# A change to a kernel

A Trainium2 kernel in Tile. Each change is traced through the code before it is run; then its result is given, and at the end why.

## The inputs

From the reference program:

~~~python
D_MODEL = 1024
BATCH = 1
SEQ = 2048
DEPTH = 1
DEC_BATCH = 8
DEC_SEQ = 8
PAST_LEN = 4096
PAGE_SIZE = 128
ATT_HEADS = 8
ATT_KV_HEADS = 2
ATT_GROUP = ATT_HEADS // ATT_KV_HEADS
ATT_HEAD_DIM = 64
ATT_WIDTH = ATT_HEADS * ATT_HEAD_DIM
KV_WIDTH = ATT_KV_HEADS * ATT_HEAD_DIM
WINDOW = 128
ATT_BLOCK = 128
ROPE_THETA = 10000.0
GLA_HEADS = 4
GLA_WIDTH = D_MODEL // 2
GLA_DV = GLA_WIDTH // GLA_HEADS
GLA_KEY_WIDTH = GLA_WIDTH // 2
GLA_DK = GLA_KEY_WIDTH // GLA_HEADS
GLA_GATE_RANK = 16
GLA_GATE_TAU = 16.0
GLA_CHUNK = 16
EPS = 1e-6
NEG = -1e30
IN_COLS = 2 * ATT_WIDTH + 2 * KV_WIDTH + 2 * GLA_KEY_WIDTH + 2 * GLA_WIDTH + GLA_GATE_RANK + 2 * D_MODEL
kernel_name = "hybrid_swa_sink_gla_parallel_adaln_step"
_drawn_inputs = setup_inputs
def setup_inputs(seed: int = 0) -> dict:
    key = jax.random.key(seed)
    ks = jax.random.split(key, 24)
    f32 = jnp.float32
    win = min(WINDOW, PAST_LEN)
    def nrm(k, shape, s=1.0):
        return jax.random.normal(k, shape, f32) * s
    return {
        'x_prompt': nrm(ks[0], (BATCH, SEQ, D_MODEL)),
        'x_sample': nrm(ks[1], (DEC_BATCH, DEC_SEQ, D_MODEL)),
        'cache_win_k': nrm(ks[2], (DEPTH, DEC_BATCH, win, ATT_KV_HEADS, ATT_HEAD_DIM)),
        'cache_win_v': nrm(ks[3], (DEPTH, DEC_BATCH, win, ATT_KV_HEADS, ATT_HEAD_DIM)),
        'state_gla': nrm(ks[4], (DEPTH, DEC_BATCH, GLA_HEADS, GLA_DK, GLA_DV)),
        'c_prompt': nrm(ks[5], (BATCH, D_MODEL)),
        'c_sample': nrm(ks[6], (DEC_BATCH, D_MODEL)),
        'norm_g': 1.0 + nrm(ks[7], (DEPTH, D_MODEL), 0.02),
        'w_ada': nrm(ks[8], (DEPTH, D_MODEL, 3 * D_MODEL), D_MODEL ** -0.5),
        'b_ada': nrm(ks[9], (DEPTH, 3 * D_MODEL), 0.02),
        'w_in': nrm(ks[10], (DEPTH, D_MODEL, IN_COLS), D_MODEL ** -0.5),
        'q_norm_g': 1.0 + nrm(ks[11], (DEPTH, ATT_HEAD_DIM), 0.02),
        'k_norm_g': 1.0 + nrm(ks[12], (DEPTH, ATT_HEAD_DIM), 0.02),
        'attn_sinks': nrm(ks[13], (DEPTH, ATT_HEADS), 0.5),
        'w_gla_gate': nrm(ks[14], (DEPTH, GLA_GATE_RANK, GLA_KEY_WIDTH), GLA_GATE_RANK ** -0.5),
        'b_gla_gate': nrm(ks[15], (DEPTH, GLA_KEY_WIDTH), 0.02),
        'gla_norm_g': 1.0 + nrm(ks[16], (DEPTH, GLA_DV), 0.02),
        'w_branch_att': nrm(ks[17], (DEPTH, ATT_WIDTH, D_MODEL), ATT_WIDTH ** -0.5),
        'w_branch_gla': nrm(ks[18], (DEPTH, GLA_WIDTH, D_MODEL), GLA_WIDTH ** -0.5),
        'w_out': nrm(ks[19], (DEPTH, D_MODEL, D_MODEL), D_MODEL ** -0.5),
    }
def setup_inputs(seed=0):
    import zlib
    import numpy as np
    out = dict(_drawn_inputs(seed))
    spreads = {}
    factors = {'q_norm_g': 200.0,
     'k_norm_g': 26.575,
     'attn_sinks': 200.0,
     'b_gla_gate': 4.985,
     'gla_norm_g': 61.586}
    for name, (base, spread) in spreads.items():
        noise = np.random.default_rng([zlib.crc32(name.encode()), seed]).standard_normal(out[name].shape)
        drawn = base * np.exp(spread * noise) if base else spread * noise
        out[name] = __import__('jax').numpy.asarray(drawn.astype(out[name].dtype))
    for name, factor in factors.items():
        out[name] = (out[name] * factor).astype(out[name].dtype)
    return out
~~~

## The kernel

This version passes the check below. Parts that the changes do not touch are left out, as marked.

~~~python
from contextlib import ExitStack
import numpy as np
import concourse.bass as bass
import concourse.tile as tile
from concourse import mybir
F32 = mybir.dt.float32
F32R = mybir.dt.float32r
I32 = mybir.dt.int32
AF = mybir.ActivationFunctionType
ALU = mybir.AluOpType
AX = mybir.AxisListType
PSUM = bass.MemoryType.PSUM
DRAM = bass.MemoryType.DRAM
P = 128
D = 1024
NC = 8
NPT = 16
ST = 64
EPS = 1e-6
NEG = -1e30
NQK = 640
NA1 = 784
def f(ap):
    return ap.bitcast(F32)
class K:
    def __init__(self, tc, ins, outs):
        self.tc = tc
        self.nc = tc.nc
        self.i = ins
        self.o = outs
def mm3(nc, out, lh, rh, first, last):
    (l0, l1), (r0, r1) = lh, rh
    nc.tensor.matmul(out, l0, r0, start=first, stop=False)
    nc.tensor.matmul(out, l0, r1, start=False, stop=False)
    nc.tensor.matmul(out, l1, r0, start=False, stop=last)
def prologue(k, cp):
    nc, I = k.nc, k.i
    k.cT = cp.tile([P, NC, 32], F32, tag="cT", name="cT")
    nc.sync.dma_start(k.cT, I["cT"])
    k.ident = cp.tile([P, P], F32, tag="ident", name="ident")
    nc.sync.dma_start(k.ident, I["ident"])
    k.bT = cp.tile([P, 2, NC], F32, tag="bT", name="bT")
    nc.sync.dma_start(k.bT, I["b_adaT"])
    k.sel9 = cp.tile([P, 9], F32, tag="sel9", name="sel9")
    nc.sync.dma_start(k.sel9, I["sel9"])
    k.ng = cp.tile([P, NC], F32, tag="ng", name="ng")
    nc.sync.dma_start(k.ng, I["norm_gT"])
    k.mhalf = cp.tile([P, 16], F32, tag="mhalf", name="mhalf")
    nc.gpsimd.memset(k.mhalf, -0.5)
    k.A = cp.tile([P, NC, 9], F32, tag="A", name="A")
    k.B = cp.tile([P, NC, 9], F32, tag="B", name="B")
    e = cp.tile([P, NC, 32], F32, tag="e", name="e")
# ... lines 53 to 56 left out
def c_rows(k, sp, pp, w, name):
    nc = k.nc
    n = int(np.prod(w[0].shape[1:]))
    ps = pp.tile([P, 512], F32, tag="pt", name=name)
    for d in range(NC):
        r = slice(d % 4 * 32, d % 4 * 32 + 32)
        nc.tensor.matmul(ps[r, :n], k.cT[:, d, :], w[d], start=(d < 4), stop=(d >= 4),
                         tile_position=(0, r.start), skip_group_check=True)
    m = sp.tile([P, 512], F32, tag="crows", name="s" + name, bufs=2)
    nc.vector.tensor_copy(m[:, :n], ps[:, :n])
    return m
def modulation(k, sp, pp, midway):
    nc = k.nc
    w = [sp.tile([P, NC, 2, P], F32, tag=f"wada{j}", name=f"wada{j}") for j in range(NC)]
    w1 = [sp.tile([P, NA1], F32, tag=f"w1_{j}", name=f"w1_{j}") for j in range(NC)]
    for j in range(NC):
        if j == NC // 2:
            midway()
        nc.sync.dma_start(w[j], k.i["w_ada"][j])
        nc.sync.dma_start(w1[j], k.i["w_a1"][:, j, :])
    m = [None] * NC
    for j in range(NC + 1):
        if j < NC:
            m[j] = c_rows(k, sp, pp, [w[j][:, d] for d in range(NC)], f"mod{j}")
        if j > 0:
            d = j - 1
            ps = pp.tile([P, 2, 9], F32, tag="pt", name=f"modT{d}")
            for u in range(2):
                nc.tensor.matmul(ps[:, u, :], m[d][:, u * P:(u + 1) * P], k.sel9, start=True, stop=True)
            nc.vector.tensor_scalar(k.B[:, d, :], ps[:, 0, :], k.bT[:, 0, d:d + 1], None, op0=ALU.add)
            nc.vector.tensor_scalar(k.A[:, d, :], ps[:, 1, :], k.bT[:, 1, d:d + 1], 1.0, op0=ALU.add, op1=ALU.add)
            nc.vector.tensor_scalar(k.A[:, d, :], k.A[:, d, :], k.ng[:, d:d + 1], None, op0=ALU.mult)
            yield d, w1[d]
def rstd_small(k, pool, ssq, T, n, name, tag):
    nc = k.nc
    w = ssq.shape[-1]
    r = pool.tile([P, w], F32, tag=tag, name=name, bufs=4)
    nc.gpsimd.tensor_scalar(r[:T], ssq[:T], 1.0 / n, EPS, op0=ALU.mult, op1=ALU.add)
    nc.gpsimd.tensor_tensor(r[:T], r[:T], k.mhalf[:T, :w], op=ALU.pow)
    return r
def phase_a1(k, cp, dp):
    tc, nc, I, O = k.tc, k.nc, k.i, k.o
    k.h_dram = {}
    k.oa_dram = {}
    with ExitStack() as es:
        wp = es.enter_context(tc.tile_pool(name="a1w", bufs=1))
        xp = es.enter_context(tc.tile_pool(name="a1x", bufs=2))
        ps_f = es.enter_context(tc.tile_pool(name="a1pf", bufs=1, space=PSUM))
        ps_d = es.enter_context(tc.tile_pool(name="a1pd", bufs=2, space=PSUM))
        ps_s = es.enter_context(tc.tile_pool(name="a1ps", bufs=2, space=PSUM))
        ps_o = es.enter_context(tc.tile_pool(name="a1po", bufs=1, space=PSUM))
        ps_t = es.enter_context(tc.tile_pool(name="a1pt", bufs=2, space=PSUM))
        whi = wp.tile([P, NC, NA1], F32R, tag="whi", name="whi")
        wlo = wp.tile([P, NC, NA1], F32R, tag="wlo", name="wlo")
        cw = es.enter_context(tc.tile_pool(name="a1c", bufs=1))
        ctx = {}
        def load(i):
            T = P if i < NPT else ST
            c = ctx[i] = {"T": T}
            c["x"] = xp.tile([P, D], F32, tag="x", name=f"x{i}", bufs=3)
            nc.sync.dma_start(c["x"][:T], I["x_prompt"][i * P:(i + 1) * P, :] if i < NPT else I["x_sample"])
        load(k.tiles[0])
        load(k.tiles[1])
        with tc.tile_pool(name="a1m", bufs=1) as mp:
            for d, w in modulation(k, mp, ps_t, lambda: load(k.tiles[2])):
                nc.scalar.copy(whi[:, d, :], w)
                nc.vector.tensor_tensor(wlo[:, d, :], w, f(whi[:, d, :]), op=ALU.subtract)
        sp = es.enter_context(tc.tile_pool(name="a1s", bufs=2, reuse_waits="tile"))
        trig = cw.tile([P, 17, 2, 64], F32, tag="trig", name="trig")
        nc.sync.dma_start(trig, I["trig"])
        gq = cw.tile([P, 2, 2, 64], F32, tag="gq", name="gq")
        nc.sync.dma_start(gq, I["qk_g"])
        ck = es.enter_context(tc.tile_pool(name="a1k", bufs=1))
        sink = ck.tile([P, 8], F32, tag="sink", name="sink")
        nc.sync.dma_start(sink, I["sinks"])
        nc.gpsimd.tensor_scalar(sink, sink, 8.0, None, op0=ALU.mult)
        band = ck.tile([P, 2, P], F32, tag="band", name="band")
        nc.sync.dma_start(band, I["band"])
        band2 = ck.tile([P, 2, P], F32, tag="band2", name="band2")
        nc.sync.dma_start(band2[:, 0, :], I["band"][:, 1, :])
        nc.sync.dma_start(band2[:, 1, :], I["band"][:, 0, :])
        kThi = ck.tile([P, 3, P], F32R, tag="kThi", name="kThi")
        kTlo = ck.tile([P, 3, P], F32R, tag="kTlo", name="kTlo")
        def front(i):
            c = ctx[i]
            T, x = c["T"], c["x"]
            early = i in k.tiles[:2]
            xn = xp.tile([P, D], F32, tag="xh", name=f"xn{i}", bufs=4)
            ssq = xp.tile([P, 1], F32, tag="ssq", name=f"ssq{i}")
            nc.scalar.activation(xn[:T], x[:T], AF.Square, accum_out=ssq[:T])
            rs = rstd_small(k, xp, ssq, T, D, f"rs{i}", "rs")
            nc.gpsimd.tensor_scalar(xn[:T], x[:T], rs[:T, 0:1], 1.0, op0=ALU.mult, op1=ALU.mult)
            h = xp.tile([P, NC, P], F32, tag="xh", name=f"h{i}", bufs=4)
            for g in range(2):
                pt = ps_f.tile([P, 4, P], F32, tag="pf", name=f"pt{i}_{g}")
                for j in range(4):
                    d = g * 4 + j
                    nc.tensor.transpose(pt[:, j, :T], xn[:T, d * P:(d + 1) * P], k.ident[:T, :T])
                if early:
                    nc.vector.tensor_copy(h[:, g * 4:g * 4 + 4, :], pt)
                elif i < NPT:
                    for j in range(4):
                        d = g * 4 + j
                        nc.scalar.activation(h[:, d, :], pt[:, j, :], AF.Identity,
                                             bias=k.B[:, d, 0:1], scale=k.A[:, d, 0:1])
                else:
                    hv = h[:, g * 4:g * 4 + 4, :T].rearrange("p d (b t) -> p d b t", b=8)
                    Ab = k.A[:, g * 4:g * 4 + 4, 1:9].unsqueeze(3).to_broadcast((P, 4, 8, 8))
                    Bb = k.B[:, g * 4:g * 4 + 4, 1:9].unsqueeze(3).to_broadcast((P, 4, 8, 8))
                    nc.vector.tensor_tensor(hv, pt[:, :, :T].rearrange("p d (b t) -> p d b t", b=8), Ab, op=ALU.mult)
                    nc.vector.tensor_tensor(hv, hv, Bb, op=ALU.add)
            hs = xp.tile([P, 2, NC, P], F32R, tag="hs", name=f"hs{i}")
            for d in range(NC if early else 1):
                ds = slice(d, d + 1) if early else slice(0, NC)
                if early:
                    nc.scalar.activation(h[:, d, :], h[:, d, :], AF.Identity, bias=k.B[:, d, 0:1], scale=k.A[:, d, 0:1])
                nc.vector.tensor_copy(hs[:, 0, ds, :T], h[:, ds, :T])
                nc.vector.tensor_tensor(hs[:, 1, ds, :T], h[:, ds, :T], f(hs[:, 0, ds, :T]), op=ALU.subtract)
            hd = dp.tile([P, 2, NC, T], F32R, tag=f"hd{i}", name=f"hd{i}")
            nc.sync.dma_start(f(hd), f(hs[:, :, :, :T]))
            k.h_dram[i] = hd
            c["hs"] = hs
        def dense(i):
            c = ctx[i]
            T, hs = c["T"], c["hs"]
            raw = sp.tile([P, NA1], F32, tag="raw", name=f"raw{i}", bufs=2)
            rg = ((0, 512), (512, NA1))
            early = k.tiles.index(i)
            pool, tag = (ps_s, "sc") if early == 1 else (ps_d, "pd")
            pd = [pool.tile([P, 512], F32, tag=tag, name=f"pd{i}_{lo}") for lo, _ in rg]
            steps = [(d, u) for u in range(2) for d in range(NC)]
            if early < 2:
                steps.sort()
            for d, u in steps:
                lo, hi = rg[u]
                for n, (a, b) in enumerate(((0, 0), (0, 1), (1, 0))):
                    nc.tensor.matmul(pd[u][:T, :hi - lo], hs[:, a, d, :T], (whi, wlo)[b][:, d, lo:hi],
                                     start=(d == 0 and n == 0), stop=(d == NC - 1 and n == 2))
            for u, (lo, hi) in enumerate(rg):
                nc.scalar.copy(raw[:T, lo:hi], pd[u][:T, :hi - lo])
            c["raw"] = raw
        def rope(i):
            c = ctx[i]
            T, raw = c["T"], c["raw"]
            sq = sp.tile([P, NQK], F32, tag="sq", name=f"sq{i}", bufs=1)
            nc.scalar.activation(sq[:T], raw[:T, 0:NQK], AF.Square)
            ss = sp.tile([P, 10], F32, tag="ss", name=f"ss{i}")
            nc.vector.reduce_sum(ss[:T], sq[:T].rearrange("p (h d) -> p h d", d=64), axis=AX.X)
            rq = rstd_small(k, sp, ss, T, 64, f"rq{i}", "rq")
            qk = raw[:, 0:NQK].rearrange("p (h d) -> p h d", d=64)
            n0 = 8 if i < NPT else 0
            nc.vector.tensor_tensor(qk[:T, n0:10], qk[:T, n0:10],
                                    rq[:T, n0:10].unsqueeze(2).to_broadcast((T, 10 - n0, 64)), op=ALU.mult)
            v = sp.tile([P, P], F32, tag="v", name=f"v{i}", bufs=6)
            nc.scalar.copy(v[:T], raw[:T, NQK:NQK + P])
            nc.scalar.copy(k.lr[:T, i, 0:16], raw[:T, NQK + P:NA1])
            tab = sp.tile([P, 2, 2, 64], F32, tag="tab", name=f"tab{i}")
            for u in range(2):
                nc.gpsimd.tensor_tensor(tab[:T, u], trig[:T, i], gq[:T, u], op=ALU.mult)
            r1 = sp.tile([P, 10, 64], F32, tag="r1", name=f"r1{i}")
            r2 = sp.tile([P, 10, 64], F32, tag="r2", name=f"r2{i}")
# ... lines 218 to 225 left out
            rq_ = sp.tile([P, 4, 2, 64], F32, tag="rq_", name=f"rq_{i}", bufs=3)
            rk = sp.tile([P, 2, 64], F32, tag="rk", name=f"rk{i}", bufs=3)
# ... lines 228 to 234 left out
        def split_t(i, c, pt, dst_hi, dst_lo, src):
            nc.scalar.copy(dst_hi, src)
            nc.vector.tensor_tensor(dst_lo, src, f(dst_hi), op=ALU.subtract)
        def softmax(i, sm, mx, n, sk, w, rq):
            nm = sp.tile([P, n], F32, tag="nm", name=f"nm{i}")
            es_ = sp.tile([P, n], F32, tag="es", name=f"es{i}")
            dn = sp.tile([P, n], F32, tag="dn", name=f"dn{i}")
            if rq is not None:
                nc.vector.tensor_tensor(mx, mx, rq, op=ALU.mult)
                rs = sp.tile([P, n], F32, tag="rs8", name=f"rs8{i}")
# ... lines 245 to 257 left out
        def attna(i):
# ... lines 259 to 261 left out
            pq = ps_s.tile([P, 4, P], F32, tag="sc", name=f"pq{i}")
            for j in range(4):
                nc.tensor.transpose(pq[:, j, :], q[:, j].rearrange("p a d -> p (a d)"), k.ident)
            qT = sp.tile([P, 2, 4, P], F32R, tag="qT", name=f"qT{i}")
            split_t(i, c, pq, qT[:, 0], qT[:, 1], pq)
            pk = ps_s.tile([P, 4, P], F32, tag="sc", name=f"pk{i}")
# ... lines 268 to 277 left out
            sm = sp.tile([P, 8, 2 * P], F32, tag="sm", name=f"sm{i}", bufs=3)
            mx = sp.tile([P, 8], F32, tag="mx", name=f"mx{i}")
            for g in range(2):
                scs = [ps_s.tile([P, 2, 2 * P], F32, tag="sc", name=f"sc{i}_{g}_{u}") for u in range(2)]
# ... lines 282 to 295 left out
        def attnb(i):
            c, cprev = ctx[i], ctx.get(i - 1)
            sm, order = c["sm"], c["order"]
            nk = len(order)
            po = ps_o.tile([P, 4, P], F32, tag="po", name=f"po{i}")
            pT = sp.tile([P, 2, 8, P], F32, tag="pT", name=f"pT{i}", bufs=1)
            for n, s in enumerate(order):
                for g in range(2):
                    pt = ps_t.tile([P, 4, P], F32, tag="pt", name=f"pp{i}_{n}_{g}")
                    for j in range(4):
                        nc.tensor.transpose(pt[:, j, :], sm[:, g * 4 + j, n * P:(n + 1) * P], k.ident)
                    (nc.scalar.copy if g else nc.vector.tensor_copy)(pT[:, n, g * 4:g * 4 + 4, :], pt)
            for n, s in enumerate(order):
                vv = (cprev if s == 0 else c)["v"]
                for kv in range(2):
                    nc.tensor.matmul(po[kv * 64:kv * 64 + 64], vv[:, kv * 64:kv * 64 + 64], pT[:, n, kv * 4:kv * 4 + 4, :],
                                     start=(n == 0), stop=(n == nk - 1), skip_group_check=True)
            oT = sp.tile([P, 4, P], F32, tag="oT", name=f"oT{i}")
            nc.scalar.copy(oT, po)
            od = dp.tile([P, 4, P], F32, tag=f"od{i}", name=f"od{i}")
            nc.sync.dma_start(od, oT)
            k.oa_dram[i] = od
        def attn_sample():
# ... lines 319 to 321 left out
            W = P + ST
# ... lines 323 to 327 left out
            pq = ps_t.tile([P, 4, P], F32, tag="pt", name="spq")
            for g in range(4):
                nc.tensor.transpose(pq[:, g, :T], q[:T, g].rearrange("p a d -> p (a d)"), k.ident[:T, :T])
            qT = sp.tile([P, 8, 4, 8], F32, tag="sqT", name="sqT", bufs=1)
            nc.scalar.copy(qT, pq[:, :, :T].rearrange("p g (b t) -> p b g t", b=8))
            kvc = sp.tile([P, 2, 8, P], F32, tag="sm", name="skvc", bufs=3)
# ... lines 334 to 336 left out
            msk = sp.tile([P, 2, W], F32, tag="smk", name="smk", bufs=1)
            nc.sync.dma_start(msk, I["smask"])
            ssk = sp.tile([P, 2, 2], F32, tag="ssk", name="ssk", bufs=1)
            nc.sync.dma_start(ssk, I["ssinks"])
            nc.gpsimd.tensor_scalar(ssk, ssk, 8.0, None, op0=ALU.mult)
            kT = sp.tile([P, 8, W], F32, tag="skT", name="skT", bufs=1)
            for g in range(2):
                pt = ps_t.tile([P, 4, P], F32, tag="pt", name=f"spk{g}")
# ... lines 345 to 347 left out
            pt = ps_t.tile([P, 4, P], F32, tag="pt", name="spkn")
            nc.tensor.transpose(pt[:, 0, :T], kk[:T].rearrange("p a d -> p (a d)"), k.ident[:T, :T])
            nc.vector.tensor_copy(kT[:, :, P:W], pt[:, 0:1, :T].to_broadcast((P, 8, T)))
            sm = sp.tile([P, 4, W], F32, tag="sm", name="ssm", bufs=3)
            mx = sp.tile([P, 4], F32, tag="mx", name="smx")
            for bg in range(2):
                for kv in range(2):
                    sc = ps_s.tile([P, 2, 2 * P], F32, tag="sc", name=f"ssc{bg}_{kv}")
# ... lines 356 to 367 left out
            pT = sp.tile([P, 2, 4, P], F32, tag="pT", name="spT", bufs=1)
            pt = ps_t.tile([P, 4, P], F32, tag="pt", name="spp0")
# ... lines 370 to 372 left out
            pt = ps_t.tile([P, 4, P], F32, tag="pt", name="spp1")
# ... lines 374 to 376 left out
            po = ps_o.tile([P, 4, P], F32, tag="po", name="spo")
            for kv in range(2):
                rows = slice(kv * 64, kv * 64 + 64)
                for bg in range(2):
                    pv = pT[:, :, bg * 2 + kv, :].rearrange("p s (b g t) -> p s b g t", b=4, g=4)
                    ov = po[rows, :, bg * 32:bg * 32 + 32].rearrange("p g (b t) -> p b g t", b=4)
                    nc.tensor.matmul(ov, v[:ST, rows], pv[:ST, 1], start=True, stop=False, skip_group_check=True)
                    for bl in range(4):
                        nc.tensor.matmul(ov[:, bl], vc[:, bg * 4 + bl, rows], pv[:, 0, bl],
                                         start=False, stop=(bl == 3), skip_group_check=True)
            oT = sp.tile([P, 4, ST], F32, tag="oT", name="soT")
            nc.scalar.copy(oT, po[:, :, :ST])
            od = dp.tile([P, 4, ST], F32, tag="od_s", name="od_s")
            nc.sync.dma_start(od, oT)
            k.oa_dram[i] = od
        def a(i):
            attna(i) if i < NPT else attn_sample()
        def b(i):
            if i < NPT:
                attnb(i)
        def gate(i):
            if i == k.tiles[0]:
                gate_rows(k, xp, sp, ps_t, dp)
        pipeline(k.tiles, ((front, 1), (a, 4), (b, 5), (load, 0), (rope, 3), (dense, 2), (gate, 5)), skip=(load, 3))
def pipeline(items, stages, skip=(None, 0)):
    for n in range(len(items) + max(lag for _, lag in stages)):
        for fn, lag in stages:
            if (skip[1] if fn is skip[0] else 0) <= n - lag < len(items):
                fn(items[n - lag])
def phase_a2(k, cp, dp):
    tc, nc, I, O = k.tc, k.nc, k.i, k.o
    k.og_dram = {}
    with ExitStack() as es:
        wp = es.enter_context(tc.tile_pool(name="a2w", bufs=1, reuse_waits="tile"))
        ps = lambda name, bufs: es.enter_context(tc.tile_pool(name=name, bufs=bufs, space=PSUM, reuse_waits="tile"))
        ps_z, ps_d, ps_e, ps_t, ps_o, ps_l = ps("a2pz", 1), ps("a2pd", 2), ps("a2pe", 1), ps("a2pt", 1), ps("a2po", 1), ps("a2pl", 2)
        whi = wp.tile([P, NC, 1024], F32R, tag="whi", name="w2hi")
        wlo = wp.tile([P, NC, 1024], F32R, tag="wlo", name="w2lo")
        wg = wp.tile([17, 256], F32, tag="wg", name="wg")
        nc.sync.dma_start(wg, I["w_gate"])
        gg = wp.tile([P, 1], F32, tag="gg", name="gg")
# ... lines 418 to 420 left out
        def consts(T, m0, key):
            g = G()
            g.ms = [m0 >> n for n in range(m0.bit_length())]
            g.L, g.T, g.H = len(g.ms), T, T // 2
            W = (g.L + 1) * T
            raw = mp.tile([P, W + T], F32, tag="mraw" + key, name="mraw" + key)
            nc.sync.dma_start(raw[:T], I["sum" + key])
            sm = wp.tile([P, W + T], F32R, tag="sum" + key, name="sum" + key)
            nc.scalar.copy(sm[:T], raw[:T])
            g.M, g.dec = sm[:, :W], sm[:, W:W + T]
            return g
        def buffers(g, key):
            T = g.T
            g.mask = cw.tile([P, g.L, g.H], I32, tag="mask" + key, name="mask" + key)
            nc.sync.dma_start(g.mask[:T], I["mask" + key])
            g.nb = 2 if T == P else 1
            g.AT, g.Q, g.QB = [], [], []
            for u in range(g.nb):
                at = cw.tile([P, 4, T], F32, tag=f"AT{key}{u}", name=f"AT{key}{u}")
                nc.gpsimd.memset(at, 0.0)
                q = cw.tile([P, 2, g.L, 2, g.H], F32, tag=f"Q{key}{u}", name=f"Q{key}{u}")
                nc.gpsimd.memset(q, 0.0)
                if T == P:
                    qb = cw.tile([P, 2, 2, T], F32, tag=f"QB{u}", name=f"QB{u}")
                    nc.gpsimd.memset(qb, 0.0)
                    g.QB.append(qb)
                g.AT.append(at)
                g.Q.append(q)
        with tc.tile_pool(name="a2m", bufs=1, reuse_waits="tile") as mp:
            gp, gs = consts(P, 64, "p"), consts(ST, 4, "s")
            for d in range(NC):
                w = mp.tile([P, 1024], F32, tag=f"w2_{d}", name=f"w2_{d}")
                nc.sync.dma_start(w, I["w_a2"][:, d, :])
                nc.scalar.copy(whi[:, d, :], w)
                nc.vector.tensor_tensor(wlo[:, d, :], w, f(whi[:, d, :]), op=ALU.subtract)
        cw = es.enter_context(tc.tile_pool(name="a2c", bufs=1, reuse_waits="tile"))
        buffers(gp, "p")
        buffers(gs, "s")
        sp = es.enter_context(tc.tile_pool(name="a2s", bufs=2, reuse_waits="tile"))
        st = {}
        ctx = {}
        def load(i):
            T = P if i < NPT else ST
            c = ctx[i] = {"T": T, "g": gp if i < NPT else gs}
            c["hs"] = sp.tile([P, 2, NC, P], F32R, tag="hs", name=f"g_hs{i}", bufs=3)
            nc.sync.dma_start(f(c["hs"][:, :, :, :T]), f(k.h_dram[i]))
        def decay(i):
            c = ctx[i]
            T = c["T"]
            pz = ps_z.tile([P, 512], F32, tag="z", name=f"g_lr{i}")
            nc.tensor.transpose(pz[:17, :T], k.lr[:T, i, :], k.ident[:T, :T])
            lrT = sp.tile([17, P], F32, tag="lrT", name=f"lrT{i}")
            nc.scalar.copy(lrT[:, :T], pz[:17, :T])
            pz = ps_z.tile([P, 512], F32, tag="z", name=f"g_z{i}")
            nc.tensor.matmul(pz[:T, :256], lrT[:, :T], wg, start=True, stop=True)
            az = sp.tile([P, 256], F32, tag="az", name=f"az{i}")
            nc.scalar.activation(az[:T], pz[:T, :256], AF.Abs)
            nc.scalar.activation(az[:T], az[:T], AF.Exp, scale=-1.0)
            nc.scalar.activation(az[:T], az[:T], AF.Ln, bias=1.0)
            nc.vector.scalar_tensor_tensor(az[:T], pz[:T, :256], 0.0, az[:T], op0=ALU.min, op1=ALU.subtract)
            la = sp.tile([P, 2, 256], F32R, tag="la", name=f"la{i}")
            nc.scalar.copy(la[:T, 0], az[:T])
            nc.vector.tensor_tensor(la[:T, 1], az[:T], f(la[:T, 0]), op=ALU.subtract)
            c["la"] = la
        def sums(i):
            c = ctx[i]
            T, g, la = c["T"], c["g"], c["la"]
            W = (g.L + 1) * T
            X = sp.tile([P, 2, 1024], F32, tag="X", name=f"X{i}", bufs=3)
            for j in range(2):
                for c0 in range(0, W, 512):
                    c1 = min(W, c0 + 512)
                    pe = ps_e.tile([P, 512], F32, tag="e", name=f"g_e{i}_{j}_{c0}")
                    for n in range(2):
                        nc.tensor.matmul(pe[:, :c1 - c0], la[:T, n, j * P:(j + 1) * P], g.M[:T, c0:c1],
                                         start=(n == 0), stop=(n == 1))
                    nc.scalar.activation(X[:, j, c0:c1], pe[:, :c1 - c0], AF.Exp)
            pe = ps_z.tile([P, 512], F32, tag="z", name=f"g_d{i}")
            for n in range(2):
                nc.tensor.matmul(pe[:T, :256], g.dec[:T], la[:T, n, :], start=(n == 0), stop=(n == 1))
            kd = sp.tile([P, 256], F32, tag="kd", name=f"kd{i}")
            nc.scalar.activation(kd[:T], pe[:T, :256], AF.Exp)
            c.update(X=X, kd=kd)
        def project(i):
            c = ctx[i]
            T, hs = c["T"], c["hs"]
            pd = [ps_d.tile([P, 512], F32, tag="pd", name=f"g_pd{i}_{u}") for u in range(2)]
            for u in range(2):
                for d in range(NC):
                    for n, (a, b) in enumerate(((0, 0), (0, 1), (1, 0))):
                        nc.tensor.matmul(pd[u][:T], hs[:, a, d, :T], (whi, wlo)[b][:, d, u * 512:u * 512 + 512],
                                         start=(d == 0 and n == 0), stop=(d == NC - 1 and n == 2))
            q = sp.tile([P, 256], F32, tag="q", name=f"g_q{i}")
            nc.scalar.activation(q[:T], pd[0][:T, 0:256], AF.Copy, scale=0.125)
            kk = sp.tile([P, 256], F32, tag="k", name=f"g_k{i}")
            nc.vector.tensor_copy(kk[:T], pd[0][:T, 256:512])
            v = sp.tile([P, 512], F32, tag="v", name=f"g_v{i}", bufs=3)
            nc.scalar.copy(v[:T], pd[1][:T])
            c.update(q=q, k=kk, v=v)
        def operands(i):
            c = ctx[i]
            T, g, q, kk, v, X, kd = c["T"], c["g"], c["q"], c["k"], c["v"], c["X"], c["kd"]
            L, H = g.L, g.H
            sl = L * T
            pt = ps_t.tile([P, 512], F32, tag="t", name=f"g_t{i}")
            for n, s in enumerate((q, kk)):
                for j in range(2):
                    c0 = (n * 2 + j) * P
                    nc.tensor.transpose(pt[:, c0:c0 + T], s[:T, j * P:(j + 1) * P], k.ident[:T, :T])
            qkT = sp.tile([P, 2, 2, P], F32, tag="qkT", name=f"qkT{i}")
            pt4 = pt.rearrange("p (a b c) -> p a b c", a=2, b=2)
            nc.vector.tensor_copy(qkT[:, 1, :, :T], pt4[:, 1, :, :T])
            nc.scalar.copy(qkT[:, 0, :, :T], pt4[:, 0, :, :T])
            Kl = sp.tile([P, 2, L, T], F32, tag="K" + ("p" if i < NPT else "s"), name=f"K{i}", bufs=g.nb)
            for j in range(2):
                nc.gpsimd.tensor_tensor(
                    Kl[:, j], qkT[:, 1, j:j + 1, :T].to_broadcast((P, L, T)),
                    X[:, j, 0:sl].rearrange("p (l t) -> p l t", l=L), op=ALU.mult)
            Q = g.Q[i % g.nb]
            right = lambda ap, m: ap.rearrange("p g (n s m) -> p g n s m", s=2, m=m)[:, :, :, 1, :]
            for l, m in enumerate(g.ms):
                for j in range(2):
                    r = slice(j * 64, j * 64 + 64)
                    nc.vector.tensor_tensor(
                        Q[r, :, l, j, :].rearrange("p g (n m) -> p g n m", m=m), right(qkT[r, 0, :, :T], m),
                        right(X[r, :, l * T:(l + 1) * T], m), op=ALU.mult)
            if i < NPT:
                qb = g.QB[i % g.nb]
                for j in range(2):
                    r = slice(j * 64, j * 64 + 64)
                    nc.vector.tensor_tensor(qb[r, :, j, :], qkT[r, 0], X[r, :, sl:sl + P], op=ALU.mult)
            nc.gpsimd.tensor_tensor(kd[:T], kd[:T], kk[:T], op=ALU.mult)
            dg = sp.tile([P, 4], F32, tag="dg", name=f"dg{i}")
            pr = sp.tile([P, 256], F32, tag="pr", name=f"pr{i}", bufs=1)
            nc.gpsimd.tensor_tensor(pr[:T], q[:T], kk[:T], op=ALU.mult)
            nc.vector.reduce_sum(dg[:T], pr[:T].rearrange("p (h d) -> p h d", h=4), axis=AX.X)
            dv = sp.tile([P, 4, P], F32, tag="dv", name=f"dv{i}")
            nc.gpsimd.tensor_tensor(dv[:T], v[:T].rearrange("p (h d) -> p h d", h=4),
                                    dg[:T].unsqueeze(2).to_broadcast((T, 4, P)), op=ALU.mult)
            c.update(Kl=Kl, Q=Q, qkT=qkT, dv=dv)
        def levels(i):
            c = ctx[i]
            T, g, Kl, Q = c["T"], c["g"], c["Kl"], c["Q"]
            L, H = g.L, g.H
            AT = c["AT"] = g.AT[i % g.nb]
            for l0 in range(0, L, 2):
                pl = ps_l.tile([P, 2, 4, 64], F32, tag="l", name=f"g_l{i}_{l0}")
                for l in range(l0, min(L, l0 + 2)):
                    for j in range(2):
                        nc.tensor.matmul(pl[:T, l - l0, 2 * j:2 * j + 2, :H], Kl[:, j, l, :], Q[:, j, l],
                                         start=True, stop=True)
                for l in range(l0, min(L, l0 + 2)):
                    m = g.ms[l]
                    n = H // m
                    nc.vector.copy_predicated(
                        AT[:T].rearrange("p h (n s m) -> p h n s m", s=2, m=m)[:, :, :, 1, :],
                        g.mask[:T, l, :].rearrange("p (n m) -> p n m", m=m).unsqueeze(1).to_broadcast((T, 4, n, m)),
                        pl[:T, l - l0, :, :H].rearrange("p h (n m) -> p h n m", m=m))
        def output(i):
            c = ctx[i]
            T, g, X, kd, v, AT, dv, qkT = c["T"], c["g"], c["X"], c["kd"], c["v"], c["AT"], c["dv"], c["qkT"]
            sl = g.L * T
            po = ps_o.tile([P, 4, P], F32, tag="o", name=f"g_o{i}")
            if i < NPT:
                first = i == k.tiles[0]
                qb = g.QB[i % g.nb]
                for h in range(4):
                    if not first:
                        nc.tensor.matmul(po[:, h, :], qb[:, h // 2, h % 2, :], st["S"][:, h // 2, :], start=True, stop=False)
                    nc.tensor.matmul(po[:, h, :], AT[:, h, :], v[:, h * P:(h + 1) * P], start=first, stop=True)
                pS = ps_t.tile([P, 2, P], F32, tag="t", name=f"g_s{i}")
                for h in range(4):
                    j, r = h // 2, slice(h % 2 * 64, h % 2 * 64 + 64)
                    nc.tensor.matmul(pS[r, j, :], kd[:, h * 64:h * 64 + 64], v[:, h * P:(h + 1) * P],
                                     start=True, stop=True, skip_group_check=True)
                S = sp.tile([P, 2, P], F32, tag="S", name=f"S{i}")
                if first:
                    nc.vector.tensor_copy(S, pS)
                else:
# ... lines 600 to 602 left out
                st["S"] = S
                if i == NPT - 1:
                    for j in range(2):
                        nc.sync.dma_start(O["pg"][2 * j:2 * j + 2].rearrange("h k v -> (h k) v"), S[:, j])
            else:
                S0 = sp.tile([P, 2, 8, P], F32, tag="X", name="S0", bufs=3)
                for j in range(2):
                    nc.sync.dma_start(S0[:, j], I["s0"][:, 2 * j:2 * j + 2].rearrange("b h k v -> (h k) b v"))
                qbs = []
                for j in range(2):
                    qb = sp.tile([P, 2, 8, 72], F32, tag="raw", name=f"sqb{j}", bufs=2)
                    nc.gpsimd.memset(qb, 0.0)
                    for hh in range(2):
                        r = slice(hh * 64, hh * 64 + 64)
                        nc.vector.tensor_tensor(qb[r, hh, :, 0:8], qkT[r, 0, j, :T].rearrange("p (b t) -> p b t", b=8),
                                                X[r, j, sl:sl + T].rearrange("p (b t) -> p b t", b=8), op=ALU.mult)
                    qbs.append(qb.rearrange("p h b t -> p h (b t)"))
                for h in range(4):
                    nc.tensor.matmul(po[:T, h, :], AT[:T, h, :], v[:T, h * P:(h + 1) * P], start=True, stop=False)
                    for b in range(8):
                        nc.tensor.matmul(po[:T, h, :], qbs[h // 2][:, h % 2, b * 64:b * 64 + 64], S0[:, h // 2, b, :],
                                         start=False, stop=(b == 7))
                bm = sp.tile([ST, 8], F32, tag="bm", name="bm", bufs=1)
                nc.sync.dma_start(bm, I["bmask"])
                km = sp.tile([ST, 8, 256], F32, tag="hs", name="km", bufs=3)
                nc.gpsimd.tensor_tensor(km, kd[:T].unsqueeze(1).to_broadcast((T, 8, 256)),
                                        bm.unsqueeze(2).to_broadcast((T, 8, 256)), op=ALU.mult)
                for b in range(8):
                    pS = ps_t.tile([P, 2, P], F32, tag="t", name=f"g_ss{b}")
                    for h in range(4):
                        j, r = h // 2, slice(h % 2 * 64, h % 2 * 64 + 64)
                        nc.tensor.matmul(pS[r, j, :], km[:, b, h * 64:h * 64 + 64], v[:T, h * P:(h + 1) * P],
                                         start=True, stop=True, skip_group_check=True)
                    for j in range(2):
                        c0 = sl + b * 8 + 7
                        nc.vector.scalar_tensor_tensor(S0[:, j, b], S0[:, j, b], X[:, j, c0:c0 + 1], pS[:, j],
                                                       op0=ALU.mult, op1=ALU.add)
                for j in range(2):
                    nc.sync.dma_start(O["sg"][:, 2 * j:2 * j + 2].rearrange("b h k v -> (h k) b v"), S0[:, j])
            nc.vector.tensor_tensor(dv[:T], po[:T], dv[:T], op=ALU.add)
            sq = sp.tile([P, P], F32, tag="sq", name=f"g_sq{i}", bufs=1)
            ss = sp.tile([P, 4], F32, tag="ss", name=f"g_ssq{i}")
# ... lines 645 to 649 left out
        def store(i):
            c = ctx[i]
            T, dv = c["T"], c["dv"]
            pt = ps_t.tile([P, 4, P], F32, tag="t", name=f"g_ot{i}")
            for h in range(4):
                nc.tensor.transpose(pt[:, h, :T], dv[:T, h], k.ident[:T, :T])
            oT = sp.tile([P, 4, P], F32, tag="oT", name=f"g_oT{i}", bufs=1)
            nc.scalar.activation(oT[:, :, :T], pt[:, :, :T], AF.Copy, scale=gg[:, 0:1])
            od = dp.tile([P, 4, T], F32, tag=f"og{i}", name=f"og{i}")
            nc.sync.dma_start(od, oT[:, :, :T])
            k.og_dram[i] = od
        pipeline(k.tiles, ((store, 5), (output, 4), (levels, 3), (operands, 2), (load, 0), (decay, 1), (sums, 1), (project, 1)))
def phase_de(k, cp, dp, blocks):
    tc, nc, I, O = k.tc, k.nc, k.i, k.o
    with ExitStack() as es:
        bp = es.enter_context(tc.tile_pool(name="deb", bufs=1))
        wp = es.enter_context(tc.tile_pool(name="dew", bufs=2))
        sp = es.enter_context(tc.tile_pool(name="des", bufs=2))
        pp = es.enter_context(tc.tile_pool(name="dep", bufs=8, space=PSUM))
        NB = 576
        gates = {}
        for key, r0, r1 in (("p", 0, P), ("s", P, 192)):
            gates[key] = bp.tile([r1 - r0, D], F32, tag="gate" + key, name="gate" + key)
            nc.sync.dma_start(gates[key], k.gates[r0:r1, :])
        def unit(name, src):
            raw = wp.tile([P, NC, 256], F32, tag="raw", name="r" + name)
            nc.sync.dma_start(raw, src)
            hi = wp.tile([P, NC, 256], F32R, tag="hi", name="h" + name)
            lo = wp.tile([P, NC, 256], F32R, tag="lo", name="l" + name)
            nc.scalar.copy(hi, raw)
            nc.gpsimd.tensor_tensor(lo, raw, f(hi), op=ALU.subtract)
            return hi, lo
        for bi, tl in enumerate(blocks):
            sizes = [P if t < NPT else ST for t in tl]
            N = sum(sizes)
# ... lines 685 to 687 left out
            h = bp.tile([P, 2, NC, NB], F32R, tag="h", name=f"d_h{bi}")
            o = bp.tile([P, 2, NC, NB], F32R, tag="o", name=f"d_o{bi}")
            m = bp.tile([P, 2, NC, NB], F32R, tag="m", name=f"d_m{bi}")
# ... lines 691 to 693 left out
            def product(name, w, cs, rows, x, xr):
                ps = [pp.tile([P, 512], F32, tag="ps", name=f"{name}_{u}") for u in range(ns)]
                for n0, r in enumerate(rows):
                    for n, (a, b) in enumerate(((0, 0), (0, 1), (1, 0))):
                        for u, (s0, s1) in enumerate(spl):
                            nc.tensor.matmul(ps[u][:, :s1 - s0], w[a][:, r, cs:cs + P], x[:, b, xr[n0], s0:s1],
                                             start=(n0 == 0 and n == 0), stop=(n0 == len(rows) - 1 and n == 2))
                return ps
            def split(dst, c, s0, s1, src):
                nc.scalar.copy(dst[:, 0, c, s0:s1], src)
                nc.vector.tensor_tensor(dst[:, 1, c, s0:s1], src, f(dst[:, 0, c, s0:s1]), op=ALU.subtract)
            R8 = list(range(8))
            for zu in range(4):
                w = unit(f"z{bi}_{zu}", I["w_z"][zu])
                for c in range(2):
                    zc = zu * 2 + c
                    od = k.oa_dram if zc < 4 else k.og_dram
                    orw = sp.tile([P, NB], F32, tag="orw", name=f"orw{bi}_{zc}", bufs=3)
# ... lines 712 to 714 left out
                    for u, (s0, s1) in enumerate(spl):
                        n = s1 - s0
                        sg = sp.tile([P, 512], F32, tag="sg", name=f"sg{bi}_{zc}_{u}")
# ... lines 718 to 721 left out
            for dj2 in range(4):
                wm = [unit(f"m{bi}_{dj2 * 2 + c}", I["w_m"][dj2 * 2 + c]) for c in range(1)]
                for c in range(2):
# ... lines 725 to 730 left out
                    for src, dst, nm in ((pa, sa, "sa"), (pg, sg, "sgg")):
                        for u, (s0, s1) in enumerate(spl):
                            t = sp.tile([P, 512], F32, tag=nm, name=f"{nm}{bi}_{dj}_{u}")
# ... lines 734 to 745 left out
            for e in range(4):
                w = unit(f"e{bi}_{e}", I["w_o"][e])
                cs = slice(e * 256, e * 256 + 256)
                for t, o0, T in zip(tl, offs, sizes):
                    src = I["x_prompt"][t * P:(t + 1) * P, cs] if t < NPT else I["x_sample"][:, cs]
                    dst = O["yp"][t * P:(t + 1) * P, cs] if t < NPT else O["ys"][:, cs]
                    x = sp.tile([P, 256], F32, tag="x", name=f"d_x{t}_{e}", bufs=3)
                    nc.sync.dma_start(x[:T], src)
                    ps = pp.tile([P, 512], F32, tag="ps", name=f"e{t}_{e}")
# ... lines 755 to 759 left out
                    y = sp.tile([P, 256], F32, tag="y", name=f"d_y{t}_{e}", bufs=3)
# ... lines 761 to 763 left out
def gate_rows(k, xp, sp, pp, dp):
    tc, nc, I = k.tc, k.nc, k.i
    k.gates = dp.tile([192, D], F32, tag="gates", name="gates")
    sel = sp.tile([P, 192], F32, tag="sel", name="sel", bufs=1)
    nc.sync.dma_start(sel, I["sel"])
    for n in range(2):
        cs = slice(n * 512, n * 512 + 512)
        w = []
        for g in range(4):
            t = xp.tile([P, 2, 512], F32, tag="x", name=f"wgt{n}_{g}", bufs=3)
            nc.sync.dma_start(t, I["w_adag"][n, g])
            w += [t[:, 0], t[:, 1]]
        m = c_rows(k, sp, pp, w, f"gate{n}")
        nc.sync.dma_start(m[9:10, :], I["b_gate"][:, cs])
        for c0, c1 in ((0, P), (P, 192)):
            pg = pp.tile([P, 512], F32, tag="pt", name=f"gb{n}_{c0}")
            nc.tensor.matmul(pg[:c1 - c0], sel[:, c0:c1], m, start=True, stop=True)
            gt = sp.tile([P, 512], F32, tag="oT", name=f"gate{n}_{c0}")
            nc.scalar.copy(gt[:c1 - c0], pg[:c1 - c0])
            nc.sync.dma_start(k.gates[c0:c1, cs], gt[:c1 - c0])
def build(tc, ins, outs, tiles=None, hook=None, phases="123"):
    k = K(tc, ins, outs)
    nc = tc.nc
    k.tiles = tiles if tiles is not None else list(range(NPT + 1))
    with ExitStack() as es:
        cp = es.enter_context(tc.tile_pool(name="cp", bufs=1))
        dp = es.enter_context(tc.tile_pool(name="dp", bufs=1, space=DRAM))
        k.lr = cp.tile([P, 17, 17], F32, tag="lr", name="lr")
# ... lines 792 to 797 left out
        if "3" in phases:
            nb = min(4, len(k.tiles))
            bl = [k.tiles[j:j + 4] for j in range(0, len(k.tiles) // 4 * 4, 4)]
            rest = k.tiles[len(k.tiles) // 4 * 4:]
            if rest:
                bl[-1] = bl[-1] + rest
# ... lines 804 to 806 left out
INV_FREQ = [
# ... lines 808 to 903 left out
OUTS = {
# ... lines 905 to 907 left out
def kernel(**inputs):
# ... lines 909 to 912 left out
    ins = {n: nc.dram_tensor("in_" + n, a.shape, mybir.dt.from_np(a.dtype), kind="ExternalInput").ap()
           for n, a in arrays.items()}
    outs = {n: nc.dram_tensor("out_" + n, s, F32, kind="ExternalOutput").ap() for n, s in OUTS.items()}
# ... lines 916 to 925 left out
~~~

## The check

Each version is built for the chip and then run in the instruction-level simulator with its race detector on. The run must end, and the outputs must be finite and agree with the reference within bounds. A version can fail by a data race, a semaphore race, a deadlock, NaN or inf, wrong values, a read of memory that it has not written, or a refusal by the build. The simulator fills memory that was never written with NaN and refuses most reads of bytes that still belong to an earlier tile. Tile gives a tile its slot at its first write; tiles of one tag take their slots in the order in which the code first writes them, while other ready work may be reordered; a deadlock over slots is found when the kernel is built. The race detector takes semaphore waits and drains, with what follows from them, as order. Queue order serves between TensorE's matmuls and transposes, except in the row-tile case below; on another engine it does not order a compute instruction's write after an earlier compute instruction's read, whatever the distance. It also counts as data races, when nothing orders them, two engines on one PSUM bank and 32-partition quadrant, reads included; two matmuls from different row tiles of one tiling mode into one bank and quadrant; and two Pool instructions in which different Q7 cores both read or both write the same 16 partitions, the cores being counted from each operand's start partition. A wait on an engine's compute instruction covers its earlier compute instructions. Most reads of SBUF or PSUM bytes last written under another tensor's name are refused, padding included.

## Change 1, to the kernel above

~~~diff
--- before.py
+++ after.py
@@ -20,6 +20,7 @@
 NEG = -1e30
 NQK = 640
 NA1 = 784
+SAMPLE_AT = 8
 def f(ap):
     return ap.bitcast(F32)
 class K:
@@ -115,10 +116,10 @@
             c = ctx[i] = {"T": T}
             c["x"] = xp.tile([P, D], F32, tag="x", name=f"x{i}", bufs=3)
             nc.sync.dma_start(c["x"][:T], I["x_prompt"][i * P:(i + 1) * P, :] if i < NPT else I["x_sample"])
-        load(k.tiles[0])
-        load(k.tiles[1])
+        load(k.order[0])
+        load(k.order[1])
         with tc.tile_pool(name="a1m", bufs=1) as mp:
-            for d, w in modulation(k, mp, ps_t, lambda: load(k.tiles[2])):
+            for d, w in modulation(k, mp, ps_t, lambda: load(k.order[2])):
                 nc.scalar.copy(whi[:, d, :], w)
                 nc.vector.tensor_tensor(wlo[:, d, :], w, f(whi[:, d, :]), op=ALU.subtract)
         sp = es.enter_context(tc.tile_pool(name="a1s", bufs=2, reuse_waits="tile"))
@@ -140,7 +141,7 @@
         def front(i):
             c = ctx[i]
             T, x = c["T"], c["x"]
-            early = i in k.tiles[:2]
+            early = i in k.order[:2]
             xn = xp.tile([P, D], F32, tag="xh", name=f"xn{i}", bufs=4)
             ssq = xp.tile([P, 1], F32, tag="ssq", name=f"ssq{i}")
             nc.scalar.activation(xn[:T], x[:T], AF.Square, accum_out=ssq[:T])
@@ -179,9 +180,9 @@
         def dense(i):
             c = ctx[i]
             T, hs = c["T"], c["hs"]
-            raw = sp.tile([P, NA1], F32, tag="raw", name=f"raw{i}", bufs=2)
+            raw = xp.tile([P, NA1], F32, tag="raw", name=f"raw{i}", bufs=2)
             rg = ((0, 512), (512, NA1))
-            early = k.tiles.index(i)
+            early = k.order.index(i)
             pool, tag = (ps_s, "sc") if early == 1 else (ps_d, "pd")
             pd = [pool.tile([P, 512], F32, tag=tag, name=f"pd{i}_{lo}") for lo, _ in rg]
             steps = [(d, u) for u in range(2) for d in range(NC)]
@@ -395,9 +396,9 @@
             if i < NPT:
                 attnb(i)
         def gate(i):
-            if i == k.tiles[0]:
+            if i == k.order[0]:
                 gate_rows(k, xp, sp, ps_t, dp)
-        pipeline(k.tiles, ((front, 1), (a, 4), (b, 5), (load, 0), (rope, 3), (dense, 2), (gate, 5)), skip=(load, 3))
+        pipeline(k.order, ((front, 1), (a, 4), (b, 5), (load, 0), (rope, 3), (dense, 2), (gate, 5)), skip=(load, 3))
 def pipeline(items, stages, skip=(None, 0)):
     for n in range(len(items) + max(lag for _, lag in stages)):
         for fn, lag in stages:
@@ -423,7 +424,7 @@
             g.ms = [m0 >> n for n in range(m0.bit_length())]
             g.L, g.T, g.H = len(g.ms), T, T // 2
             W = (g.L + 1) * T
-            raw = mp.tile([P, W + T], F32, tag="mraw" + key, name="mraw" + key)
+            raw = hp.tile([P, 2, NC, P], F32, tag="hs", name="mraw" + key, bufs=3).rearrange("p a b c -> p (a b c)")[:, :W + T]
             nc.sync.dma_start(raw[:T], I["sum" + key])
             sm = wp.tile([P, W + T], F32R, tag="sum" + key, name="sum" + key)
             nc.scalar.copy(sm[:T], raw[:T])
@@ -446,13 +447,14 @@
                     g.QB.append(qb)
                 g.AT.append(at)
                 g.Q.append(q)
-        with tc.tile_pool(name="a2m", bufs=1, reuse_waits="tile") as mp:
-            gp, gs = consts(P, 64, "p"), consts(ST, 4, "s")
-            for d in range(NC):
-                w = mp.tile([P, 1024], F32, tag=f"w2_{d}", name=f"w2_{d}")
-                nc.sync.dma_start(w, I["w_a2"][:, d, :])
-                nc.scalar.copy(whi[:, d, :], w)
-                nc.vector.tensor_tensor(wlo[:, d, :], w, f(whi[:, d, :]), op=ALU.subtract)
+        hp = es.enter_context(tc.tile_pool(name="a2h", bufs=2, reuse_waits="tile"))
+        gp, gs = consts(P, 64, "p"), consts(ST, 4, "s")
+        for d in range(0, NC, 2):
+            w = hp.tile([P, 2, 1024], F32, tag="hs", name=f"w2_{d}", bufs=3)
+            nc.sync.dma_start(w, I["w_a2"][:, d:d + 2, :])
+            for n in range(2):
+                nc.scalar.copy(whi[:, d + n, :], w[:, n])
+                nc.vector.tensor_tensor(wlo[:, d + n, :], w[:, n], f(whi[:, d + n, :]), op=ALU.subtract)
         cw = es.enter_context(tc.tile_pool(name="a2c", bufs=1, reuse_waits="tile"))
         buffers(gp, "p")
         buffers(gs, "s")
@@ -462,23 +464,23 @@
         def load(i):
             T = P if i < NPT else ST
             c = ctx[i] = {"T": T, "g": gp if i < NPT else gs}
-            c["hs"] = sp.tile([P, 2, NC, P], F32R, tag="hs", name=f"g_hs{i}", bufs=3)
+            c["hs"] = hp.tile([P, 2, NC, P], F32R, tag="hs", name=f"g_hs{i}", bufs=3)
             nc.sync.dma_start(f(c["hs"][:, :, :, :T]), f(k.h_dram[i]))
         def decay(i):
             c = ctx[i]
             T = c["T"]
             pz = ps_z.tile([P, 512], F32, tag="z", name=f"g_lr{i}")
             nc.tensor.transpose(pz[:17, :T], k.lr[:T, i, :], k.ident[:T, :T])
-            lrT = sp.tile([17, P], F32, tag="lrT", name=f"lrT{i}")
+            lrT = hp.tile([17, P], F32, tag="lrT", name=f"lrT{i}")
             nc.scalar.copy(lrT[:, :T], pz[:17, :T])
             pz = ps_z.tile([P, 512], F32, tag="z", name=f"g_z{i}")
             nc.tensor.matmul(pz[:T, :256], lrT[:, :T], wg, start=True, stop=True)
-            az = sp.tile([P, 256], F32, tag="az", name=f"az{i}")
+            az = hp.tile([P, 256], F32, tag="az", name=f"az{i}")
             nc.scalar.activation(az[:T], pz[:T, :256], AF.Abs)
             nc.scalar.activation(az[:T], az[:T], AF.Exp, scale=-1.0)
             nc.scalar.activation(az[:T], az[:T], AF.Ln, bias=1.0)
             nc.vector.scalar_tensor_tensor(az[:T], pz[:T, :256], 0.0, az[:T], op0=ALU.min, op1=ALU.subtract)
-            la = sp.tile([P, 2, 256], F32R, tag="la", name=f"la{i}")
+            la = hp.tile([P, 2, 256], F32R, tag="la", name=f"la{i}")
             nc.scalar.copy(la[:T, 0], az[:T])
             nc.vector.tensor_tensor(la[:T, 1], az[:T], f(la[:T, 0]), op=ALU.subtract)
             c["la"] = la
@@ -510,11 +512,11 @@
                     for n, (a, b) in enumerate(((0, 0), (0, 1), (1, 0))):
                         nc.tensor.matmul(pd[u][:T], hs[:, a, d, :T], (whi, wlo)[b][:, d, u * 512:u * 512 + 512],
                                          start=(d == 0 and n == 0), stop=(d == NC - 1 and n == 2))
-            q = sp.tile([P, 256], F32, tag="q", name=f"g_q{i}")
+            q = hp.tile([P, 256], F32, tag="q", name=f"g_q{i}")
             nc.scalar.activation(q[:T], pd[0][:T, 0:256], AF.Copy, scale=0.125)
-            kk = sp.tile([P, 256], F32, tag="k", name=f"g_k{i}")
+            kk = hp.tile([P, 256], F32, tag="k", name=f"g_k{i}")
             nc.vector.tensor_copy(kk[:T], pd[0][:T, 256:512])
-            v = sp.tile([P, 512], F32, tag="v", name=f"g_v{i}", bufs=3)
+            v = hp.tile([P, 512], F32, tag="v", name=f"g_v{i}", bufs=3)
             nc.scalar.copy(v[:T], pd[1][:T])
             c.update(q=q, k=kk, v=v)
         def operands(i):
@@ -582,7 +584,7 @@
             sl = g.L * T
             po = ps_o.tile([P, 4, P], F32, tag="o", name=f"g_o{i}")
             if i < NPT:
-                first = i == k.tiles[0]
+                first = i == k.order[0]
                 qb = g.QB[i % g.nb]
                 for h in range(4):
                     if not first:
@@ -605,26 +607,25 @@
                     for j in range(2):
                         nc.sync.dma_start(O["pg"][2 * j:2 * j + 2].rearrange("h k v -> (h k) v"), S[:, j])
             else:
-                S0 = sp.tile([P, 2, 8, P], F32, tag="X", name="S0", bufs=3)
+                S0 = hp.tile([P, 2, 8, P], F32, tag="hs", name="S0", bufs=3)
                 for j in range(2):
                     nc.sync.dma_start(S0[:, j], I["s0"][:, 2 * j:2 * j + 2].rearrange("b h k v -> (h k) b v"))
-                qbs = []
                 for j in range(2):
-                    qb = sp.tile([P, 2, 8, 72], F32, tag="raw", name=f"sqb{j}", bufs=2)
+                    qb = sp.tile([P, 2, 8, 72], F32, tag="sqb", name=f"sqb{j}", bufs=1)
                     nc.gpsimd.memset(qb, 0.0)
                     for hh in range(2):
                         r = slice(hh * 64, hh * 64 + 64)
                         nc.vector.tensor_tensor(qb[r, hh, :, 0:8], qkT[r, 0, j, :T].rearrange("p (b t) -> p b t", b=8),
                                                 X[r, j, sl:sl + T].rearrange("p (b t) -> p b t", b=8), op=ALU.mult)
-                    qbs.append(qb.rearrange("p h b t -> p h (b t)"))
-                for h in range(4):
-                    nc.tensor.matmul(po[:T, h, :], AT[:T, h, :], v[:T, h * P:(h + 1) * P], start=True, stop=False)
-                    for b in range(8):
-                        nc.tensor.matmul(po[:T, h, :], qbs[h // 2][:, h % 2, b * 64:b * 64 + 64], S0[:, h // 2, b, :],
-                                         start=False, stop=(b == 7))
+                    qb = qb.rearrange("p h b t -> p h (b t)")
+                    for h in (2 * j, 2 * j + 1):
+                        nc.tensor.matmul(po[:T, h, :], AT[:T, h, :], v[:T, h * P:(h + 1) * P], start=True, stop=False)
+                        for b in range(8):
+                            nc.tensor.matmul(po[:T, h, :], qb[:, h % 2, b * 64:b * 64 + 64], S0[:, j, b, :],
+                                             start=False, stop=(b == 7))
                 bm = sp.tile([ST, 8], F32, tag="bm", name="bm", bufs=1)
                 nc.sync.dma_start(bm, I["bmask"])
-                km = sp.tile([ST, 8, 256], F32, tag="hs", name="km", bufs=3)
+                km = hp.tile([ST, 8, 256], F32, tag="hs", name="km", bufs=3)
                 nc.gpsimd.tensor_tensor(km, kd[:T].unsqueeze(1).to_broadcast((T, 8, 256)),
                                         bm.unsqueeze(2).to_broadcast((T, 8, 256)), op=ALU.mult)
                 for b in range(8):
@@ -658,7 +659,7 @@
             od = dp.tile([P, 4, T], F32, tag=f"og{i}", name=f"og{i}")
             nc.sync.dma_start(od, oT[:, :, :T])
             k.og_dram[i] = od
-        pipeline(k.tiles, ((store, 5), (output, 4), (levels, 3), (operands, 2), (load, 0), (decay, 1), (sums, 1), (project, 1)))
+        pipeline(k.order, ((store, 5), (output, 4), (levels, 3), (operands, 2), (load, 0), (decay, 1), (sums, 1), (project, 1)))
 def phase_de(k, cp, dp, blocks):
     tc, nc, I, O = k.tc, k.nc, k.i, k.o
     with ExitStack() as es:
@@ -785,6 +786,9 @@
     k = K(tc, ins, outs)
     nc = tc.nc
     k.tiles = tiles if tiles is not None else list(range(NPT + 1))
+    k.order = [i for i in k.tiles if i < NPT]
+    if NPT in k.tiles:
+        k.order.insert(min(SAMPLE_AT, len(k.order)), NPT)
     with ExitStack() as es:
         cp = es.enter_context(tc.tile_pool(name="cp", bufs=1))
         dp = es.enter_context(tc.tile_pool(name="dp", bufs=1, space=DRAM))
~~~

### Trace

1. The hunks in order.
 - `SAMPLE_AT = 8` is added. `build` makes `k.order` = [0..7, 16, 8..15].
 - In `phase_a1`, the preloads, `early`, `dense`, `gate` and the pipeline use `k.order`. Tag `raw` moves from `sp` to `xp`, still bufs=2.
 - In `phase_a2`, pool `a2m` goes and pool `a2h` (`hp`) comes. `mraw*`, the `w_a2` staging (now two rows of d per tile), `hs`, `lrT`, `az`, `la`, `q`, `k` and `v` live in `hp`.
 - `first` uses `k.order[0]`.
 - `S0` moves from tag `X` to tag `hs`, and `km` to the new `hs`. `sqb` has its own tag with bufs=1, and its matmuls move inside the j loop.
 - The a2 pipeline uses `k.order`.

2. Who defines `k.order` before its use? `build` sets it right after `k.tiles`, before the phases. The insert is at min(8, 16) = 8. `phase_de` still takes its blocks from `k.tiles`, and `h_dram`, `oa_dram` and `og_dram` are keyed by i with one DRAM tag each. All 17 entries exist before phase 3, whatever the order.

3. a1, loads. `load(order[0..2])` is done by hand, and `skip=(load, 3)` starts the pipeline at item 3. `x` has 3 slots. At n=8 `load(16)` writes 64 rows and `front(16)` at n=9 reads `[:T]`. The next user of that slot writes all 128 rows.

4. a1, does tile 8 still find tile 7? `attnb(8)` takes `ctx.get(7)["v"]`. Tile 8 has position 9, so `attnb(8)` runs at n=14, ahead of `rope` in that trip. After v7 (n=10) come v16 (n=11), v8 (n=12) and v9 (n=13), so four of the 6 slots are in use. The key slots of `kThi` are picked in omitted lines of `attna`. `attn_sample` builds its own `skT`, and its omitted lines are not guessed at.

5. a1, tag `sm`, 3 slots. At n=12 `a(16)` precedes `b(7)`. The writes run sm5, sm6, sm7, skvc, ssm, sm8. skvc takes sm5's slot (read by `b(5)` at n=10). ssm takes sm6's slot (`b(6)`, n=11). sm8 is written at n=13, and in the code `b(7)` reads sm7 before that, at n=12. This is the pattern tile 15 had with the sample behind it, and the new successor closes too. `pT` (1 slot) is written as spT, then pT7, then pT8; each reader precedes the next writer in the code. `po` behaves likewise.

6. a1 space: `raw` in `xp` now coexists with pool `a1m`, as `xp` is opened before it. Bytes per partition, with 32-byte padding:
 - cp: cT 1024, ident 512, bT 64, sel9 64, ng 32, mhalf 64, A 288, B 288, e 1024, lr 1184 = 4544.
 - whi and wlo: 50176.
 - xp: x 12288, xh 16384, hs 16384, ssq 64, rs 128, raw 6272 = 51520.
 - cw: trig 8704, gq 1024 = 9728.
 - a1m: wada 65536, w1 25088, crows 4096 = 94720.
 
 The sum is 210688. The Trainium skill gives 224 KiB less 16 KiB on trn2, about 208 KiB. It fits with about 2,100 to spare, provided omitted lines of `prologue` and `build` add no large tile. Later in a1 `sp` loses what `xp` gains.

7. a2 setup, tag `hs`, 3 slots of 8192 bytes: mrawp (0), mraws (1), w2_0 (2), w2_2 (0), w2_4 (1), w2_6 (2), then g_hs0 (0). For "p", L = 7, W = 1024 and W + T = 1152 of 2048 columns; for "s" it is 320. The DMA writes `raw[:T]` of exactly the view that `nc.scalar.copy(sm[:T], raw[:T])` reads. `w_a2[:, d:d+2, :]` matches [P, 2, 1024], and d = 0, 2, 4, 6 with n = 0, 1 covers all eight rows of whi and wlo. `hp` is bound before `consts` is called.

8. a2 space. wp 72480 (whi and wlo 65536, wg 1024, gg 32, sums 5888). hp 41984. cw 27264. sp, the printed tags: X 24576, kd 2048, qkT 4096, Kp 14336, Ks 1536, dg 64, pr 1024, dv 4096, S 2048, sqb 4608, bm 32, sq 512, ss 64, oT 2048 = 61088. With cp 4544 the sum of these is 207360. The steady sum falls by 4608 against before (two `raw` slots to one `sqb`), so unseen small tags fitted in less room.

9. a2, middle trip n=12: does putting `S0` and `km` in `hs` starve the loads? Written by position, the tag order is hs9, hs10, hs11, S0, km, hs12. S0 takes hs9's slot, last read by project(9) at n=10. km takes hs10's slot, read by project(10) at n=11. hs12 takes hs11's slot, read by project(11), which stands after load(12) in the code. Can that close a cycle? Project(11)'s matmuls need hs11, the weights and two `pd` slots. Those slots are emptied by q, k and v of position 10, where v10 needs output of position 7 (n=11). Nothing there needs hs12. Later `hs` tiles then wait for km's readers and for the `sg` stores of S0.

10. a2, tag `kd`, 2 slots. kd of position 10 (sums, n=11) needs the sample's kd, read by the km product at n=12. km needs project(10)'s matmuls and `bm`. Would plain code order on ScalarE hang? kd10's Exp would stand ahead of the `oT` copy of `store(7)`, whose DMA precedes S0's on the sync queue. S0 feeds the first `sqb` matmuls, the second `memset` waits for those, and km stands behind it on Pool. That is a loop only if the emitted order is code order.

11. Step 10 needs a test against the passing schedule. There, kd(p+2) already waits for output(p)'s pS matmuls. Those need the one `t` slot of `ps_t`, which the later-coded `oT` copy of store(p-1) frees on the same ScalarE. So strict code order would stop the passing kernel as well. Ready work overtakes a write whose slot is not free. Taking true dependencies and tag order only, kd10 → km → project(10) → pd of 9 → v of 6 → output(6) ends in finished work, so there is no cycle.

12. Other rings with the sample in the middle.
 - X, 3 slots: the sample's X is last read in output at n=12, and `sums` of position 11 takes it later in that trip.
 - v, 3 slots: same shape, `project` comes last.
 - qkT, 2 slots: the sample reads it in output at n=12, and position 10 writes in `operands` after that.
 - dv: store(16) at n=13; the tag order is as for a prompt tile.
 - `AT`, `Q` and `QB` for prompt tiles are chosen by i % 2; tile 8 writes QB[0] at n=11, after output(6) at n=10. The sample uses its own `gs` buffers.

13. State: S7 is written in output(7) at n=11 and read in output(8) at n=13. The sample allocates no `S`, so 2 slots hold. `i == NPT - 1` is the last item, so `pg` gets the final state.

14. `sqb` with one slot: for j=0, memset, two products, then matmuls for h = 0, 1. For j=1 the memset waits for those matmuls, which need nothing of j=1. `S0[:, j, b, :]` equals the old `h // 2` index. The window b*64..b*64+63 of the 72-pitch row puts the eight values at offset 8b, as needed. The h groups of `po` open and close one after another in the bank, so a later `start` clears only finished groups' bits. km is read on 64 rows, all written.

15. Weighing: no read precedes its write and no index shifts. Riskiest is `km`/`S0` in the `hs` ring amid live loads; it closes on the place of `project` of position 10 at n=11, before `km`. The roughly 2,100 bytes left in a1 and a slot deadlock around `kd` are the remaining doubts. The forecast is that the version passes.

Verdict before the run: it passes the check (chance of passing: 82 in 100).

### Result

The version passed the check.

## Why change 1 passed

A near version deadlocked:

~~~text
DeadlockException: Deadlock detected!
Tile sqb1_6229 (needed by I-6230, InstMemset from kernel.py::615) is waiting for a slot of tag 'sqb' of pool 'a2s' (bufs=1); all of that tag's slots are held by sqb0_6207.
Tile S0_6204 (needed by I-6205, InstDMACopy from kernel.py::612) is waiting for a slot of tag 'X' of pool 'a2s' (bufs=3); all of that tag's slots are held by X16_5762, X8_5937, X9_6116.
Tile dv9_6384 (needed by I-6385, InstTensorTensor from kernel.py::560) is waiting for a slot of tag 'dv' of pool 'a2s' (bufs=2); all of that tag's slots are held by dv16_5919, dv8_6098.
[cut]
~~~

From that version to this one:

~~~diff
--- before.py
+++ after.py
@@ -608,5 +608,5 @@
                         nc.sync.dma_start(O["pg"][2 * j:2 * j + 2].rearrange("h k v -> (h k) v"), S[:, j])
             else:
-                S0 = sp.tile([P, 2, 8, P], F32, tag="X", name="S0", bufs=3)
+                S0 = hp.tile([P, 2, 8, P], F32, tag="hs", name="S0", bufs=3)
                 for j in range(2):
                     nc.sync.dma_start(S0[:, j], I["s0"][:, 2 * j:2 * j + 2].rearrange("b h k v -> (h k) b v"))
~~~

The riskiest spot is where `S0` gets its slot now that the sample runs mid-stream. `output` writes `S0` in trip 12, while `sums` has already filled tag `X` for the sample and the two tiles after it.

The near version kept `S0` in `tag="X"`. Its three slots were held by `X16_5762`, `X8_5937` and `X9_6116`, exactly as the message says, so `S0` had to wait for X16. The X16 tile is still read after `S0` in the same call, by the second `sqb` product and by `X[:, j, c0:c0 + 1]` in the update of `S0`. That is a cycle. `sqb1` waits for `sqb0`, whose matmuls need `S0`. `dv9` waits for `dv16`, likely a consequence, since dv16 is read only once `po` is complete.

`S0 = hp.tile([P, 2, 8, P], F32, tag="hs", name="S0", bufs=3)` breaks it. In that ring `S0` follows the `hs` tiles of tiles 8, 9 and 10, so it takes tile 8's slot. That slot is freed by `project` in trip 10, which needs nothing of the sample's output. `km` takes tile 9's slot, freed by `project` in trip 11.

With the sample last, as in the earlier kernel, `S0` in `X` took X14's slot, already read for the last time by `output` of tile 14. The slot rule comes from the check's text; the cycle comes from the code and the message.

On a chip. No chip run of this version is shown, and a pass in the simulator leaves that open.

The trace in hindsight. The forecast was right. Step 9 decided it: it placed `S0` and `km` in the slots of positions 9 and 10 and named the `project` calls that free them. Steps 10 and 11 followed the `kd` and `sqb` waits to finished work, and step 12 put the last read of the sample's X in `output` at trip 12, the fact behind the near version's deadlock, although the trace did not say what keeping `S0` in `X` would do. The byte sums, 210688 and 207360, recount correctly for the printed tags. The result settles both doubts kept in step 15: the space in a1 and a slot deadlock around `kd`. Steps 4 and 6 leaned in part on left-out lines of `attna`, `attn_sample`, `prologue` and `build`.

To carry over. When an item with a special branch moves from the end of a software pipeline to its middle, recount each ring that the branch borrows a slot from: the slot's last reader must not depend on the borrowed tile, as X16's does on `S0`.
